# A change to a kernel

A Trainium2 kernel in raw Bass. Each change is traced through the code before it is run; then its result is given, and at the end why.

## The inputs

From the reference program:

~~~python
D_MODEL = 1024
BATCH = 1
SEQ = 256
DEPTH = 2
N_MIXERS = 2
N_RET_LAYERS = (DEPTH + 1) // 2
N_MLA_LAYERS = DEPTH // 2
MIX_WIDTH = D_MODEL
MEM_LEN = 256
MEM_HEADS = 4
MEM_HEAD_DIM = 64
MEM_WIDTH = MEM_HEADS * MEM_HEAD_DIM
TOK_WIDTH = MIX_WIDTH - MEM_WIDTH
RET_HEADS = 6
RET_DK = 128
RET_DV = TOK_WIDTH // RET_HEADS
RET_CHUNK = 128
RET_IN = 4 * TOK_WIDTH + MEM_WIDTH
MLA_HEADS = 6
MLA_NOPE = 64
MLA_ROPE = 32
MLA_DV = TOK_WIDTH // MLA_HEADS
MLA_Q_RANK = 256
MLA_KV_RANK = 128
MLA_IN = MLA_Q_RANK + MLA_KV_RANK + MLA_ROPE + MEM_WIDTH
MLA_SCALE = (MLA_NOPE + MLA_ROPE) ** -0.5
Q_BLOCK = 128
D_FF = 2816
FFN_RES_WEIGHT = 0.5
ROPE_THETA = 10000.0
NORM_EPS = 1e-6
GRID_W = 64
CTX_LEN = 256
N_EVEN = (DEPTH + 1) // 2
N_ODD = DEPTH // 2
N_MOD = 6
ML_HEADS = 4
ML_DQK = 64
ML_DV = 128
ML_CHUNK = 64
ML_CONV = 3
ML_W = ML_HEADS * ML_DV
DA_HEADS = 4
DA_DQK = 64
DA_DV = 128
DA_W = DA_HEADS * DA_DV
EVEN_IN = sum(EVEN_SIZES)
MIX_W = ML_W + DA_W
WA_HEADS = 16
def setup_inputs(seed=0):
    out = dict(first_inputs(seed))
    for name, value in second_inputs(seed + 1).items():
        if name != "x":
            out[name + "_2"] = value
    return out
def setup_inputs(seed=0):
    import zlib
    import numpy as np
    out = dict(_drawn_inputs(seed))
    spreads = {}
    factors = {'mem_norm': 6.762,
     'ret_head_norm': 3.267,
     'mla_q_norm': 5.276,
     'mla_kv_norm': 3.698,
     'mod_b_2': 4.274,
     'norm1_g_2': 8.0,
     'norm2_g_2': 8.0,
     'ev_ml_conv_b_2': 8.0,
     'ev_ml_norm_g_2': 8.0,
     'ev_da_lam_2': 5.786,
     'ev_da_norm_g_2': 8.0,
     'od_sink_2': 8.0,
     'final_g_2': 2.846}
    for name, (base, spread) in spreads.items():
        noise = np.random.default_rng([zlib.crc32(name.encode()), seed]).standard_normal(out[name].shape)
        drawn = base * np.exp(spread * noise) if base else spread * noise
        out[name] = jnp.asarray(drawn.astype(out[name].dtype))
    for name, factor in factors.items():
        out[name] = (out[name] * factor).astype(out[name].dtype)
    return out
~~~

## The kernel

This version passes the check below. Parts that the changes do not touch are left out, as marked.

~~~python
import math
from contextlib import ExitStack
import numpy as np
import concourse.bass as bass
from concourse import mybir
P = 128
D = 1024
KD = D // P
SEQ = 256
MT = SEQ // P
D_FF = 2816
FT = D_FF // P
# ... lines 13 to 64 left out
    def at(self, n):
        return self.sem, self.base + n
# ... lines 67 to 91 left out
    def sbuf(self, name, shape, dtype=FP32, ctx=None):
        return (ctx or self.ctx).enter_context(self.nc.sbuf_tensor(name, shape, dtype, allow_name_mangling=True))
# ... lines 94 to 113 left out
    at = 0
# ... lines 115 to 129 left out
def load_slot(K, sp, g, row, i=0):
# ... lines 131 to 398 left out
        row = K.sbuf("row", [P, D], ctx=local)
# ... lines 400 to 649 left out
    for step in range(len(units) + 2):
# ... lines 651 to 676 left out
def attend(K, units, scale):
    names = ("scores_ready", "weights_ready", "weights_turned", "weights_copied", "out_ready", "out_taken", "max_ready")
    ready, weighed, turned, copied, out_ready, out_taken, maxed = (K.sig(n) for n in names)
    order = K.orders["dve"]
    n_units = len(units)
    masked = units[0].mask is not None
    with ExitStack() as local:
# ... lines 684 to 690 left out
        with K.block() as block:
# ... lines 692 to 695 left out
            def _(pe):
                attend_tensor(K, pe, units, 1, lambda u, m: (u.q, u.k), ready, weighed, weighed, turned, copied,
                              out_ready, out_taken, weights)
            @block.vector
            def _(dve):
                for step in range(n_units + 2):
                    u = step
                    if u < n_units:
# ... lines 704 to 707 left out
                        if u >= 2:
                            dve.wait_ge(*weighed.at(u - 1))
# ... lines 710 to 718 left out
                    if 0 <= u < n_units:
# ... lines 720 to 728 left out
            def _(act):
                for step in range(n_units + 1):
                    u = step
                    if u < n_units:
# ... lines 733 to 740 left out
                        if masked:
                            act.activation(sunk[:, u % 4:u % 4 + 1], unit.sink, ACT.Exp, bias=b)
                            act.activation(weights[:, u % 2, 0:n], raised[:, u % 2, 0:n], ACT.Exp, bias=b,
                                           accum_out=sums[:, u % 4:u % 4 + 1]).then_inc(weighed.sem, 1)
                        else:
                            act.activation(weights[:, u % 2, 0:n], K.ps[:, u % 2, 0:n], ACT.Exp, bias=b, scale=scale,
                                           accum_out=sums[:, u % 4:u % 4 + 1]).then_inc(weighed.sem, 1)
                    u = step - 1
                    if 0 <= u < n_units:
# ... lines 750 to 755 left out
    for s in (ready, weighed, turned, copied, out_ready, out_taken, maxed):
        s.past(n_units)
# ... lines 758 to 786 left out
        row = K.sbuf("row", [P, width], ctx=local)
# ... lines 788 to 828 left out
def retention(K, rows, decay, mix):
# ... lines 830 to 833 left out
    with ExitStack() as local:
# ... lines 835 to 851 left out
        ready, weighed, exped, out_ready, taken, raised = (K.sig(n) for n in (
            "scores_ready", "weights_ready", "decay_ready", "out_ready", "out_taken", "exponent_ready"))
        with K.block() as block:
# ... lines 855 to 858 left out
            def _(pe):
                for step in range(HEADS + 1):
                    h = step
                    if h < HEADS:
                        if h >= 2:
                            pe.wait_ge(*weighed.at(h - 1))
# ... lines 865 to 869 left out
                    if h >= 0:
                        pe.wait_ge(*weighed.at(h + 1))
# ... lines 872 to 881 left out
            def _(dve):
                dve.wait_ge(*lag_loaded.at(16))
                for h in range(HEADS):
# ... lines 885 to 896 left out
                    dve.tensor_tensor(scores[:, h % 2, :], keep[:, h % 2, :], K.ps[:, h % 2, :], ALU.mult)\
                       .then_inc(weighed.sem, 1)
            @block.scalar
            def _(act):
                for step in range(HEADS + 1):
                    h = step
                    if h < HEADS:
                        act.wait_ge(*raised.at(h + 1))
                        if h >= 2:
                            act.wait_ge(*weighed.at(h - 1))
# ... lines 907 to 913 left out
        for s in (ready, weighed, exped, out_ready, taken, raised):
# ... lines 915 to 1114 left out
            def _(act):
                act.dma_start(res[:, :, :], residual_view(K.residual[which])).then_inc(loaded.sem, 16)
                act.wait_ge(*loaded.at(16))
        loaded.past(16)
        norm_to_pair(K, res, pair, K.scales[:, layer, norm, which, :],
                     K.mods[:, layer, which, 3 * norm * KD:(3 * norm + 1) * KD])
def add_gated(K, layer, mod, which, first=0, keep=None):
    loaded, added, stored = K.sig("residual_loaded"), K.sig("residual_added"), K.sig("residual_stored")
    order = K.orders["dve"]
    at = (layer * MODS + mod) * D
    with ExitStack() as local:
        y = K.sbuf("y", [P, MT, D], ctx=local)
        row = K.sbuf("row", [P, D], ctx=local)
        res = keep or K.sbuf("res", [P, MT, D], ctx=local)
        with K.block() as block:
            @block.scalar
            def _(act):
                act.dma_start(row[:, :], broadcast_rows(K.mod_scratch[which, at:at + D], D)).then_inc(loaded.sem, 16)
            @block.sync
            def _(sp):
                sp.dma_start(res[:, :, :], residual_view(K.residual[which])).then_inc(loaded.sem, 16)
                stream_weights(K, sp, 0)
                if keep is None:
                    sp.wait_ge(*added.at(MT))
                    sp.dma_start(residual_view(K.scratch[which, :, :]), res[:, :, :]).then_inc(stored.sem, 16)
                    sp.wait_ge(*stored.at(16))
            @block.vector
            def _(dve):
                dve.wait_ge(*loaded.at(32))
                for t in range(MT):
                    last = dve.tensor_tensor(y[:, t, :], product(K, first + t), row[:, :], ALU.mult)
                order(dve, last)
                for t in range(MT):
                    dve.tensor_tensor(res[:, t, :], res[:, t, :], y[:, t, :], ALU.add).then_inc(added.sem, 1)
                dve.wait_ge(*added.at(MT))
    loaded.past(32), added.past(MT)
    if keep is None:
        stored.past(16)
        K.residual[which] = K.scratch[which, :, :]
def attend_two(K, units, kind, lam=None):
    mlstm = kind == "mlstm"
    names = ("scores_ready", "weights_ready", "weights_turned", "weights_copied", "out_ready", "out_taken",
             "max_ready", "exponentials_ready")
    ready, weighed, turned, copied, out_ready, out_taken, maxed, exped = (K.sig(n) for n in names)
    order = K.orders["dve"]
    n_units = len(units)
    with ExitStack() as local:
        weights = K.sbuf("weights", [P, 2, 512], ctx=local)
        K.turned_weights = K.sbuf("turned_weights", [P, 2, 512], ctx=local)
        exps = K.sbuf("exps", [P, 2, 2, 512], ctx=local)
        part = K.sbuf("part", [P, 512], ctx=local)
        small = K.sbuf("small", [P, 2, 5, 2], ctx=local)
        if mlstm:
            seen = K.sbuf("seen", [P, 2, 2, 512], ctx=local)
            product_ = K.sbuf("product", [P, 2, 512], ctx=local)
        def stats(u):
            return (small[:, u % 2, n, :] for n in range(5))
        def before(dve, u):
            unit = units[u]
            n = unit.keys
            neg, sums, floor, other, factor = stats(u)
            if u >= 2:
                dve.wait_ge(*exped.at(u - 1))
            if mlstm:
                for m in range(2):
                    last = dve.tensor_tensor_reduce(out=seen[:, u % 2, m, 0:n], in0=unit.decay[m], in1=unit.mask[m],
                                                    scale=1.0, scalar=0.0, op0=ALU.add, op1=ALU.max,
                                                    accum_out=neg[:, m:m + 1])
                order(dve, last)
                dve.tensor_scalar(neg, neg, -1.0, None, ALU.mult).then_inc(maxed.sem, 1)
            else:
                dve.wait_ge(*ready.at(u + 1))
                for m in range(2):
                    last = dve.reduce_max(neg[:, m:m + 1], K.ps[:, 2 * (u % 2) + m, 0:n], AX)
                order(dve, last)
                dve.tensor_scalar(neg, neg, -MEM_DH ** -0.5, None, ALU.mult).then_inc(maxed.sem, 1)
        def after(dve, u):
            unit = units[u]
            n = unit.keys
            neg, sums, floor, other, factor = stats(u)
# ... lines 1195 to 1200 stand in the diff
                    last = dve.tensor_tensor_reduce(out=product_[:, m, 0:n], in0=e[m], in1=K.ps[:, u % 2, 0:n],
                                                    scale=1.0, scalar=0.0, op0=ALU.mult, op1=ALU.add,
                                                    accum_out=sums[:, m:m + 1])
                order(dve, last)
                e = [product_[:, m, 0:n] for m in range(2)]
                order(dve, dve.tensor_scalar(other, sums, -1.0, None, ALU.mult))
                order(dve, dve.tensor_tensor(sums, sums, other, ALU.max))
                order(dve, dve.tensor_tensor(sums, sums, floor, ALU.max))
                order(dve, dve.reciprocal(factor, sums))
            else:
                order(dve, dve.reciprocal(factor, sums))
                order(dve, dve.tensor_scalar(factor[:, 1:2], factor[:, 1:2], lam, None, ALU.mult))
            order(dve, dve.tensor_scalar(part[:, 0:n], e[0], factor[:, 0:1], None, ALU.mult))
            if u >= 2:
                dve.wait_ge(*turned.at(u - 1))
            dve.scalar_tensor_tensor(w, e[1], factor[:, 1:2], part[:, 0:n], ALU.mult, ALU.add)\
               .then_inc(weighed.sem, 1)
        with K.block() as block:
            @block.sync
            def _(sp):
                stream_weights(K, sp, 0)
            @block.tensor
            def _(pe):
                attend_tensor(K, pe, units, 1 if mlstm else 2, lambda u, m: (u.q2, u.k2) if m else (u.q, u.k), ready,
# ... lines 1225 to 1236 stand in the diff
            @block.scalar
            def _(act):
                for step in range(n_units + 1):
                    u = step
                    if u < n_units:
                        unit = units[u]
                        n = unit.keys
                        neg, sums, floor, other, factor = stats(u)
                        act.wait_ge(*maxed.at(u + 1))
                        if u >= 2:
                            act.wait_ge(*weighed.at(u - 1))
                        for m in range(2):
                            if mlstm:
                                act.activation(floor[:, m:m + 1], unit.total[m], ACT.Exp, bias=neg[:, m:m + 1],
                                               scale=-1.0)
                                last = act.activation(exps[:, u % 2, m, 0:n], seen[:, u % 2, m, 0:n], ACT.Exp,
                                                      bias=neg[:, m:m + 1])
                            else:
                                last = act.activation(exps[:, u % 2, m, 0:n], K.ps[:, 2 * (u % 2) + m, 0:n], ACT.Exp,
                                                      bias=neg[:, m:m + 1], scale=MEM_DH ** -0.5,
                                                      accum_out=sums[:, m:m + 1])
                        last.then_inc(exped.sem, 1)
                    u = step - 1
                    if u >= 0:
                        act.wait_ge(*turned.at(u + 1))
                        if u >= 2:
                            act.wait_ge(*out_ready.at(u - 1))
                        n = units[u].keys
                        act.activation(K.turned_weights[:, u % 2, 0:n], K.ps[:, 4 + u % 2, 0:n],
                                       ACT.Copy).then_inc(copied.sem, 1)
    for s in (ready, weighed, turned, copied, out_ready, out_taken, maxed, exped):
        s.past(n_units)
def mlstm(K, pair, mix, load_mask):
    order = K.orders["dve"]
    ins = K.ins
    ntok = TILES * P
    with ExitStack() as local:
        vo = K.sbuf("ml_vo", [P, TILES, 2 * 512], ctx=local)
        gates = K.sbuf("ml_gates", [P, TILES, EV_GATES], ctx=local)
        qk = K.sbuf("ml_qk", [P, 4, ntok], ctx=local)
        decay = K.sbuf("ml_decay", [P, 2 * ML_HEADS, ntok], ctx=local)
        total = K.sbuf("ml_total", [P, TILES, 2, ML_HEADS], ctx=local)
        with ExitStack() as inner:
            padded = K.sbuf("ml_padded", [P, 4, 2, SEQ + 2], ctx=inner)
            conv = K.sbuf("ml_conv", [P, 4, 2, SEQ], ctx=inner)
            silued = K.sig("silued")
            convolved = K.sig("convolved")
            with K.block() as block:
                @block.vector
                def _(dve):
                    order(dve, dve.memset(padded[:, :, :, :], 0.0))
            project_columns(K, pair, ntok, 2, padded[:, :, :, 1:SEQ + 1])
            with K.block() as block:
                @block.vector
                def _(dve):
                    for tap in range(3):
                        for c in range(4):
                            w = K.cols[:, C_CONVW + 4 * tap + c:C_CONVW + 4 * tap + c + 1]
                            x = padded[:, c, :, tap:tap + SEQ]
                            if tap == 0:
                                last = dve.tensor_scalar(conv[:, c, :, :], x, w, K.cols[:, C_CONVB + c:C_CONVB + c + 1],
                                                         ALU.mult, ALU.add)
                            else:
                                last = dve.scalar_tensor_tensor(conv[:, c, :, :], x, w, conv[:, c, :, :],
                                                                ALU.mult, ALU.add)
                        if tap < 2:
                            order(dve, last)
                    last.then_inc(convolved.sem, 1)
                    dve.wait_ge(*silued.at(1))
                    order(dve, dve.tensor_scalar(qk[:, 2:4, :], qk[:, 2:4, :], MEM_DH ** -0.5, None, ALU.mult))
                @block.scalar
                def _(act):
                    act.wait_ge(*convolved.at(1))
                    act.activation(qk[:, :, :], conv[:, :, :, :].rearrange("p c s n -> p c (s n)"), ACT.Silu)\
                       .then_inc(silued.sem, 1)
            convolved.past(1), silued.past(1)
        project(K, pair, KD, TILES, 1024, vo)
        project(K, pair, KD, TILES, EV_GATES, gates)
        tri_loaded, exped, lned, summed, spread = (K.sig(n) for n in (
            "tri_loaded", "exponentials_ready", "logs_ready", "sums_ready", "decay_spread"))
# ... lines 1317 to 1870 left out
        row = K.sbuf("row", [P, D], ctx=local)
# ... lines 1872 to 2071 left out
~~~

## The check

Each version is built for the chip and then run in the instruction-level simulator with its race detector on. The run must end, and the outputs must be finite and agree with the reference within bounds. A version can fail by a data race, a semaphore race, a deadlock, NaN or inf, wrong values, a read of memory that it has not written, or a refusal by the build. The simulator fills memory that was never written with NaN and refuses most reads of bytes that still belong to an earlier tile.

## Change 1, to the kernel above

~~~diff
--- before.py
+++ after.py
@@ -1195,6 +1195,8 @@
             w = weights[:, u % 2, 0:n]
             e = [exps[:, u % 2, m, 0:n] for m in range(2)]
             dve.wait_ge(*exped.at(u + 1))
+            if u:
+                dve.wait_ge(*weighed.at(u))
             if mlstm:
                 dve.wait_ge(*ready.at(u + 1))
                 for m in range(2):
@@ -1225,12 +1227,12 @@
                               weighed, weighed, turned, copied, out_ready, out_taken, weights)
             @block.vector
             def _(dve):
-                for step in range(n_units + 2):
+                for step in range(n_units + 3):
                     if step < n_units:
                         before(dve, step)
                     if 0 <= step - 1 < n_units:
                         after(dve, step - 1)
-                    u = step - 2
+                    u = step - 3
                     if u >= 0:
                         dve.wait_ge(*out_ready.at(u + 1))
                         dve.tensor_copy(units[u].out, K.ps[:, 6 + u % 2, 0:units[u].dv]).then_inc(out_taken.sem, 1)
~~~

### Trace

1. Hunk by hunk.
- Hunk 1, in `after`: adds `if u: dve.wait_ge(*weighed.at(u))` ahead of both branches. It touches only the semaphore `weighed`, read by DVE.
- Hunk 2, in the vector loop: the trip count goes from `n_units + 2` to `n_units + 3`, and the drain index from `step - 2` to `step - 3`. It touches PSUM banks `6 + u % 2`, `units[u].out`, `out_ready` and `out_taken`.

2. Can the added wait be met? `weighed.at(u)` is base + u. The producer is `.then_inc(weighed.sem, 1)` on `scalar_tensor_tensor`, once per `after`. For `after(1)`, at step 2, one increment is needed; `after(0)` issued it at step 1. For `after(5)`, five are needed and units 0..4 issued five. For u = 0 the wait is skipped. Each needed increment is attached to an instruction ahead of the wait on the same queue, so it does not depend on later work. No other printed engine increments `weighed` in this function, and the base moves only by `s.past(n_units)` after the block. The increment total stays `n_units`.

3. What does that wait cover? `part` and `product_` have no `u % 2` slot. `after(u)` rewrites `product_` (mlstm) or `part`, which the previous `scalar_tensor_tensor` reads. Waiting for u increments puts that read's completion before the rewrite. The Trainium skill warns that DVE's DRAIN is no visibility fence; this is a true completion wait, so it only adds order.

4. Drain indices. Take `n_units = 4`, steps 0..6. Steps 0, 1, 2 give negative u and drain nothing. Step 3 drains unit 0 from bank 6, step 4 unit 1 from bank 7, step 5 unit 2 from bank 6, step 6 unit 3 from bank 7. All four are drained once and `out_taken` gets four increments, matching `past(n_units)`. `before` is guarded by `step < n_units` and `after` by `0 <= step - 1 < n_units`, so step 6 makes no extra call. With `n_units = 1`, steps 0..3 drain unit 0 at step 3.

5. Does the later drain let PE overwrite a bank still being read? Banks 6 and 7 alternate, so unit 2's output reuses unit 0's bank. The PE's waiting lines in `attend_tensor` are left out; only `range(len(units) + 2)` and the `out_taken` argument are shown. With two banks, the count needed before output u is `out_taken` at u - 1, which follows the copy itself and not its step number. The drain still waits `out_ready.at(u + 1)`. Adjacent units use different banks, so a copy of unit u beside the matmul of unit u + 1 does not collide. Nothing printed protects these banks by DVE step position.

6. Does the delay close a cycle? Take the PE arrangement suggested by its trip count: scores p, transpose p - 1, output p - 2. DVE at step s needs, in the attention branch, `ready` s + 1 in `before(s)`, so PE must have finished step s - 1, whose output is unit s - 3 and needs `out_taken` s - 4. On entering step s DVE has drained units 0..s - 4, which is s - 3 increments. That leaves a margin of one.
Numbers at s = 5: PE step 4 outputs unit 2 and needs one take; DVE drained units 0 and 1 at steps 3 and 4, two takes.

7. The drain at step s needs `out_ready` s - 2, from PE step s - 1. That needs `copied` s - 2 from ACT's second half at step s - 2, which needs `turned` s - 2 from PE step s - 2, and that needs `weighed` s - 2, given by `after(s - 3)`. At s = 5 that is `after(2)`, already issued at step 3. ACT's `out_ready.at(u - 1)` for unit s - 3 asks for s - 4, from PE step s - 3. No edge returns to the drain at step s.

8. `after(s - 1)` needs `exped` s and `turned` s - 2. ACT step s - 1 starts on `maxed` s, from `before(s - 1)`, and `weighed` s - 2, both already issued; its prior step needs nothing newer than step 7's chain. The tail: PE's last output, unit n - 1, needs `out_taken` n - 2, reached when DVE drains unit n - 3 at step n. For n = 4 that is two takes, units 0 and 1, at step 4. DVE then finishes at steps 5 and 6.

9. Other buffers. `weights` reuse still waits `turned.at(u - 1)`, `exps` reuse still waits `weighed.at(u - 1)` on ACT, and `small` reuse still follows `exped.at(u - 1)`. On DVE, score banks are read in `before` or `after`, which kept their steps. `units[u].out` gets the same bytes; no printed line inside the block reads it. No shape, dtype or space changes.

10. Weighing. No certain fault was found. The riskiest access is the later copy from `K.ps[:, 6 + u % 2, ...]`, closed on the DVE side by `out_ready.at(u + 1)` and its `out_taken` increment; the PE wait itself is unseen. The one-step delay keeps a margin in the slot count. The forecast is that the version runs to the end with unchanged values.

Verdict before the run: it passes the check (chance of passing: 93 in 100).

### Result

The version passed the check.

## Why change 1 passed

A near version failed with a data race:

~~~text
RaceCondition: Single-core race (core 0)
WRITE(product_11399) without proper synchronization with prior op READ(product_11399) which is DVE instruction #1480, but this WRITE is only synchronized with DVE instructions through #1479.
[cut]
~~~

From that version to this one:

~~~diff
--- before.py
+++ after.py
@@ -1196,4 +1196,6 @@
             e = [exps[:, u % 2, m, 0:n] for m in range(2)]
             dve.wait_ge(*exped.at(u + 1))
+            if u:
+                dve.wait_ge(*weighed.at(u))
             if mlstm:
                 dve.wait_ge(*ready.at(u + 1))
~~~

The weak point is `product_`, which has no `u % 2` slot. In `after(u)` the two `tensor_tensor_reduce` instructions overwrite it, while the last reader from the unit before is `scalar_tensor_tensor(w, e[1], ...)`, which carries only `.then_inc(weighed.sem, 1)`. The added `dve.wait_ge(*weighed.at(u))` waits for exactly that reader. The near version lacks only this wait, and its message names a WRITE of `product_11399` against DVE READ #1480, synchronized only through #1479. Likely #1480 is that `scalar_tensor_tensor`, with the ordered `part` instruction as #1479.

For most units, `before(dve, step)` puts an `order(dve, last)` between the read and the write. At step `n_units` there is no `before`. With n = `n_units` of at least three, the `step - 2` drain of the kernel before the change waits, at step n - 1, for `out_ready.at(n - 2)`. If the PE turns unit n - 2 before it makes output n - 3, as its trip count suggests, that wait also implies `weighed.at(n - 1)`, which covers the read. The `step - 3` drain asks there for one output less, which implies only `weighed.at(n - 2)`, so the read of unit n - 2 is left uncovered. The body of `attend_tensor` is left out, so this route is inferred.

The wait cannot hang: its u increments come from earlier instructions on the same queue.

On a chip. No chip run of this version is shown, and a pass in the simulator leaves that open.

The trace in hindsight. The forecast was right. Step 3 decided it: it tied the wait to the previous `scalar_tensor_tensor` read of the single-slot `product_`. Step 10 ranked the PSUM copy as the riskiest access, whereas the near run points to `product_`, and the trace did not ask whether the shifted drain's `out_ready` wait had also been covering that read. Steps 5 to 8 rested on a guess at the left-out `attend_tensor` order and its `out_taken` wait; the run settles that the simulator met no deadlock or bank race, without proving those particular counts.

To carry over. When an instruction is moved later in a software-pipelined DVE loop, check in the last trips, where guarded blocks drop out, whether its wait was also what covered a read before the rewrite of a single-slot buffer, and whether another completion wait still covers that read.
